# A change to a kernel

A Trainium2 kernel in raw Bass. Each change is traced through the code before it is run; then its result is given, and at the end why.

## The inputs

From the reference program:

~~~python
D_MODEL = 1024
BATCH = 1
SEQ = 256
DEPTH = 2
DEC_BATCH = 8
DEC_SEQ = 4
PAST_LEN = 2048
PAGE_SIZE = 128
N_A_LAYERS = DEPTH // 2
N_B_LAYERS = DEPTH - N_A_LAYERS
N_DENSE = (DEPTH + 1) // 2
N_MOE = DEPTH // 2
CONV_WIDTH = 31
N_HEADS = 16
HEAD_DIM = 64
N_KV_HEADS = 4
GROUP = N_HEADS // N_KV_HEADS
BLOCK = 64
TOP_N = 16
WINDOW = 512
CMP_HIDDEN = 2 * HEAD_DIM
FORCE_SCORE = 1e4
Q_BLOCK = 32
N_BUCKETS = 32
MAX_EXACT = N_BUCKETS // 2
MAX_DISTANCE = 128
D_FF = 2816
N_EXPERTS = 8
TOP_K_EXPERTS = 2
D_FF_EXPERT = 2816
KV_SLOTS = 6
PAGED_SLOTS = 4
EPS = 1e-6
NEG = -1e30
TINY = 1e-30
kernel_name = "yoco_conformer_conv_nsa_decoder_step"
~~~

The reference program's inputs, by name, type and shape:

~~~text
x_prompt: float32 [1, 256, 1024]
x_sample: float32 [8, 4, 1024]
cache_kv: float32 [160, 128, 4, 4, 64]
state_win_kv: float32 [8, 512, 2, 4, 64]
state_conv: float32 [1, 8, 30, 1024]
page_table: int32 [8, 16]
norm_mix: float32 [2, 1024]
norm_ffn: float32 [2, 1024]
norm_kv: float32 [1024]
norm_final: float32 [1024]
conv_w_pw1: float32 [1, 1024, 2048]
conv_b_pw1: float32 [1, 2048]
conv_w_dw: float32 [1, 31, 1024]
conv_b_dw: float32 [1, 1024]
conv_ln_g: float32 [1, 1024]
conv_ln_b: float32 [1, 1024]
conv_w_pw2: float32 [1, 1024, 1024]
conv_b_pw2: float32 [1, 1024]
w_kv: float32 [1024, 1536]
cmp_pos: float32 [2, 64, 64]
cmp_w1: float32 [2, 4096, 128]
cmp_w2: float32 [2, 128, 64]
nsa_w_in: float32 [1, 1024, 1072]
nsa_w_out: float32 [1, 1024, 1024]
rel_bias: float32 [32, 16]
ffn_w_gate: float32 [1, 1024, 2816]
ffn_w_up: float32 [1, 1024, 2816]
ffn_w_down: float32 [1, 2816, 1024]
moe_w_router: float32 [1, 1024, 8]
moe_w_gate: float32 [1, 8, 1024, 2816]
moe_w_up: float32 [1, 8, 1024, 2816]
moe_w_down: float32 [1, 8, 2816, 1024]
~~~

## The kernel

This version passes the check below. Parts that the changes do not touch are left out, as marked.

~~~python
import math
from contextlib import ExitStack
import numpy as np
import concourse.bass as bass
from concourse import mybir
F32 = mybir.dt.float32
I32 = mybir.dt.int32
ALU = mybir.AluOpType
ACT = mybir.ActivationFunctionType
AXX = mybir.AxisListType.X
P = 128
D = 1024
# ... lines 13 to 19 left out
NH, HD, NKV, G = 16, 64, 4, 4
KVC = NKV * HD
# ... lines 22 to 24 left out
NFREE = NBLK - 2
NBK = 32
DFF, FC = 2816, 22
NE = 8
GC = 3 * NH
EPS, NEG, TINY, FORCE = 1e-6, -1e30, 1e-30, 1e4
PAIRS = NB // 2
RING = 5
# ... lines 33 to 40 stand in the diff
    nf = np.maximum(n, 1).astype(np.float32)
    large = 16 + (np.log(nf / 16) / math.log(128 / 16) * 16).astype(np.int32)
    return np.where(n < 16, n, np.minimum(large, NBK - 1))
def constants():
    c = {}
    c["ident"] = np.eye(P)
    c["flip"] = np.eye(P)[::-1]
    y = np.arange(TOE)
    oh = np.zeros((NBK + 1, TOE))
# ... lines 50 to 53 left out
    q = np.arange(TP)
    ohc = np.zeros((NBK, 2, 4, P))
    mc = np.zeros((P, 2, 4))
    for qt in range(2):
        for n in range(4):
            d = q[qt * P:(qt + 1) * P] - (n * BLOCK + BLOCK - 1)
            ohc[bucket(d), qt, n, np.arange(P)] = 1
# ... lines 61 to 63 left out
    r = np.arange(P)
    rb, rh, rt = r // 64, (r // 4) % 16, r % 4
    def onehot(pos):
        m = np.zeros((4, NBK, len(pos)))
        for t in range(4):
            m[t, bucket(PAST + t - pos), np.arange(len(pos))] += 1
            m[t, NBK - 1] -= 1
        return m.reshape(P, -1)
    c["oh_smp"] = np.concatenate([onehot(np.arange(PAST - WIN, PAST)),
                                  onehot(PAST + np.arange(TSN) % TS),
                                  onehot(np.arange(NBLK) * BLOCK + BLOCK - 1)], 1)
    c["last_bucket"] = (np.arange(P) % NBK == NBK - 1).astype(float)[:, None]
    c["own_token"] = (np.arange(P)[:, None] // NBK == np.arange(4)[None]).astype(float)
    kb, kt = np.arange(TSN) // TS, np.arange(TSN) % TS
    mn = np.zeros((P, PAIRS, TSN))
    sel = np.zeros((TSN, PAIRS, P))
    for pr in range(PAIRS):
        mn[:, pr] = np.where((kb[None] == 2 * pr + rb[:, None]) & (kt[None] <= rt[:, None]), 0, NEG)
# ... lines 82 to 84 left out
    c["mask_win"] = np.where(np.arange(4)[None] >= rt[:, None], 0, NEG)
    c["row_head"] = (rh[:, None] == np.arange(16)[None]).astype(float)
    c["row_half"] = (rh[:, None] // 4 % 2 == np.arange(2)[None]).astype(float)
    c["same_kv"] = ((r[:, None] // 16 == r[None] // 16) & (rt[:, None] == rt[None])).astype(float)
    i = np.arange(NFREE)
    c["earlier"] = np.broadcast_to((i[None] < i[:, None]).reshape(1, -1), (P, NFREE * NFREE))
# ... lines 91 to 96 stand in the diff
def build(nc, a, out):
    ctx = ExitStack()
    with ctx:
        sem_names = {}
        def sem(name):
            if name not in sem_names:
                sem_names[name] = ctx.enter_context(nc.semaphore(name))
            return sem_names[name]
        base0 = ctx.enter_context(nc.sbuf_tensor("arena", [P, ARENA // 4], F32))
        cursor = [0]
        def view(off, *shape, parts=P):
            n = int(np.prod(shape))
# ... lines 109 to 115 left out
        def take(*shape, parts=P):
            off = cursor[0]
            cursor[0] += int(np.prod(shape))
            return view(off, *shape, parts=parts)
# ... lines 120 to 194 left out
        edge = take(NFREE)
# ... lines 196 to 200 left out
        biasc = take(2, 4, NH)
        wr = take(KD, NE)
        before = take(P)
# ... lines 204 to 209 stand in the diff
        ohtoe = take(TOE, parts=NBK + 1)
        rel33 = take(NH, parts=NBK + 1)
        ohcp = take(8, P, parts=NBK)
# ... lines 213 to 278 left out
        Ye = take(D)
# ... lines 280 to 297 left out
        rkB = take(3, NE, NE)
        HT = He.rearrange("p a b -> p (a b)")
        key8 = take(NE)
        rank8 = take(NE)
        place = take(2, NE)
        cap8 = take(NE)
        room8 = take(NE)
        sort8 = take(NE, NE)
# ... lines 306 to 314 left out
        Hs = sqflat[:, 0:8 * P].rearrange("p (a c) -> p a c", a=2)
        es = sqflat[:, 8 * P:16 * P].rearrange("p (a c) -> p a c", a=2)
# ... lines 317 to 322 left out
        zero = view(top_l0, D)
# ... lines 324 to 326 left out
        ps = ctx.enter_context(nc.psum_tensor("ps", [P, 8, 512], F32))
        xg_dram = nc.dram_tensor("xg_scratch", [(3 * NE + 2) * P, D], F32, kind="Internal").ap()
        yg_dram = nc.dram_tensor("yg_scratch", [3 * NE * P, D], F32, kind="Internal").ap()
# ... lines 330 to 334 left out
        def cols(w, c0, slot, n=256):
# ... lines 336 to 340 left out
        for j in range(4):
            for half in range(2):
                plan.append(lambda s, c=half * D + j * 256: cols(a["conv_w_pw1"][0], c, s))
        for u in range(11):
            for w in ("ffn_w_gate", "ffn_w_up"):
                plan.append(lambda s, w=w, c=u * 256: cols(a[w][0], c, s))
        for k in range(11):
            plan.append(rows2(a["ffn_w_down"][0], k))
        for j in range(6):
            plan.append(lambda s, c=j * 256: cols(a["w_kv"], c, s))
        def win_slot(s, pr, gg):
            w = a["nsa_w_in"][0]
            v = s.rearrange("p (k g q d) -> p k g q d", k=KD, g=2, q=2)
            return [(v[:, :, g2, q, :], w[:, c0:c0 + HD].rearrange("(k p) n -> p k n", p=P))
                    for q in range(2) for g2 in range(2)
                    for c0 in [512 * pr + 256 * q + HD * (2 * gg + g2)]]
        for pr in range(2):
            for gg in range(2):
                plan.append(lambda s, pr=pr, gg=gg: win_slot(s, pr, gg))
        def wout_slot(s, c0):
            w = a["nsa_w_out"][0][:, c0:c0 + 256].rearrange("(p q g d) n -> p q d g n", p=2, q=2, g=4)
            v = s.rearrange("x (p g n) -> x p g n", p=2, g=4)
            return [(v[64 * q:64 * q + 64, pr], w[pr, q]) for pr in range(2) for q in range(2)]
        for j in range(4):
            plan.append(lambda s, c=j * 256: wout_slot(s, c))
        NPRE = len(plan)
        full = [sem(f"ring_full{s}") for s in range(RING)]
        counts, need = [0] * RING, []
        for g, f in enumerate(plan):
            s = g % RING
            counts[s] += 16 * len(f(ring[:, s, :]))
            need.append((s, counts[s]))
        mfull = [(full[s], counts[s]) for s in range(RING)] + [(sem(f"kv_in{u}"), (PAIRS - 1) * (64 if u < 8 else 32))
                                                              for u in range(0, 10, 2)] + [(sem("kv_first0"), 4 * 64 + 32)]
        M0 = -(-NPRE // RING) * RING
# ... lines 376 to 383 stand in the diff
            def __call__(self, ins):
                self.n += 1
# ... lines 386 to 405 left out
        def kv_unit(eng, page, pr, u):
# ... lines 407 to 412 left out
            elif pr == 1 and u < 5:
                eng.wait_ge(sem("prompt_done"), 1)
            elif pr == 1:
# ... lines 416 to 432 left out
        def _(sp):
            def weights(g0, g1):
                for g in range(g0, g1):
                    if g >= RING:
                        sp.wait_ge(slot_used, g - RING + 1)
# ... lines 438 to 443 left out
            sp.dma_start(pagesI, a["page_table"].rearrange("b n -> (b n)").unsqueeze(0)).then_inc(sem("pt_in"), 16)
# ... lines 445 to 453 left out
            sp.wait_ge(slot_used, 8)
# ... lines 455 to 469 left out
            sp.wait_ge(sem("y_put"), YZERO)
# ... lines 471 to 479 left out
            def expert_slot(e, turn, k):
                slot = mslots[k % MRING]
                if k < 22:
                    w = a["moe_w_up" if k % 2 else "moe_w_gate"][0]
                    c0 = (k // 2) * 256
# ... lines 485 to 491 left out
            def expert_slots(e, turn, k0=0):
                for k in range(k0, 33):
                    last = k - MRING
                    sp.wait_ge(slot_used, turn * EPAD + (M0 + (4 * (last // 4) + 4 if 0 <= last < 20 else last + 1)))
                    expert_slot(e, turn, k)
            def experts(j, turn):
                e = sp.value_load(orderI[0:1, bass.ds(j, 1)], min_val=0, max_val=NE - 1)
                expert_slots(bass.ds(e, 1), turn)
            sp.wait_ge(sem("o_ready"), PAIRS)
            for k in range(MRING):
                if k < RING:
                    sp.wait_ge(slot_used, M0 + k - RING + 1)
# ... lines 504 to 520 left out
        def _(gp):
# ... lines 522 to 552 left out
            nc.gpsimd.memset(zero, 0.0).then_inc(sem("zero_made"), 1)
            gp.wait_ge(sem("zero_made"), 1)
            for b in range(3 * NE + 2):
                gp.dma_start(xg_dram[b * P:(b + 1) * P, :], zero).then_inc(sem("xg_zero"), 16)
            gp.wait_ge(sem("xg_zero"), 26 * 16)
            gp.wait_ge(sem("y_put"), YZERO)
# ... lines 559 to 579 left out
        def _(act):
# ... lines 581 to 613 left out
            for u in range(4):
                act.wait_ge(slot_used, START["pw1"] + 2 * u + 2)
# ... lines 616 to 622 left out
            def hidden_out(b):
                act.wait_ge(sem("cmp_used"), b + 1)
                bk = 2 * (b % 2)
                sc.activation(hid, ps[:, bk:bk + 2, 0:P], ACT.Copy).then_inc(sem("hid_ev"), 1)
# ... lines 627 to 633 left out
            def blocks_out(b):
                act.wait_ge(sem("co_mm"), b + 1)
                sc.activation(kcT[:, :, b, :], ps[:, 5, 0:2 * NBLK].rearrange("p (a b) -> p a b", a=2), ACT.Copy)
                sc.activation(vc[:, b, :], ps[0:NBLK, 5, 256:256 + KVC], ACT.Copy).then_inc(sem("co_ev"), 1)
# ... lines 638 to 640 left out
            for j in range(4):
                q = slice(32 * j, 32 * j + 1)
                ins = sc.activation(pz[q], ps[q, 6:8, 0:P], ACT.Copy)
            ins.then_inc(sem("pz_ready"), 1)
            act.wait_ge(sem("pb_mm"), 1)
            sc.activation(pbias, ps[:, 5, 254:256], ACT.Copy).then_inc(sem("pb_ready"), 1)
# ... lines 647 to 649 left out
            for b in range(1, NB - 1):
                hidden_out(b)
                if b == NB - 2:
                    act.wait_ge(sem("ln_sum"), 1)
                    sc.activation(rstd, ps[:, 6, 0:T], ACT.Copy, scale=1.0 / D).then_inc(sem("ln_mean"), 1)
# ... lines 655 to 659 left out
            for c in range(KD):
                if c % (KD // 2) == 0:
                    act.wait_ge(sem("ln_hat"), 1 + c // (KD // 2))
                sc.activation(xnT[:, c, :], acc[:, c, :], ACT.Silu, scale=vec[:, LNG + c:LNG + c + 1],
# ... lines 664 to 667 left out
                   .then_inc(sem("w1p_in"), 16)
                act.dma_start(w2[:, kvi, :], a["cmp_w2"][kvi]).then_inc(sem("w1p_in"), 16)
            act.wait_ge(sem("pw2_mm"), 4)
# ... lines 671 to 677 stand in the diff
                act.dma_start(dst, a[name].rearrange("p (a b) -> p a b", a=dst.shape[1])).then_inc(sem("in_att"), 16)
            for t in range(4):
                act.dma_start(rel4[32 * t:32 * t + 32, :], a["rel_bias"]).then_inc(sem("in_att"), 16)
            act.dma_start(wgate, a["nsa_w_in"][0][:, D:D + GC].rearrange("(k p) n -> p k n", p=P))\
               .then_inc(sem("in_att"), 16)
            act.dma_start(wr, a["moe_w_router"][0].rearrange("(k p) n -> p k n", p=P)).then_inc(sem("in_att"), 16)
            norm(1)
            hidden_act(NB - 1)
            def tails_out(j):
                act.wait_ge(sem("convo_mm"), j + 1)
                n, bk = (30 if j == 0 else 120), (2, 6, 2)[j]
                sc.activation(convo[0:n, j, :], ps[0:n, bk:bk + 2, :].rearrange("p a b -> p (a b)"), ACT.Copy)\
# ... lines 690 to 694 left out
            for u in range(11):
                act.wait_ge(slot_used, START["ffn"] + 2 * u + 2)
                if u >= 2:
                    act.wait_ge(sem("ffn_ev"), u - 1)
                bk = 4 * (u % 2)
                sc.activation(e0[:, u % 2], ps[:, bk:bk + 2, 0:T], ACT.Silu).then_inc(sem("ffn_exp"), 1)
# ... lines 701 to 708 stand in the diff
            act.wait_ge(sem("toe_ev"), 1)
            act.dma_start(toe_dram, toe).then_inc(sem("toe_out"), 16)
            act.wait_ge(sem("toe_out"), 16)
# ... lines 712 to 714 left out
            for j in range(6):
                act.wait_ge(slot_used, START["kv"] + j + 1)
                bk = 4 * (j % 2)
                sc.activation(kv[:, 0:2, j * KVC:(j + 1) * KVC], ps[:, bk:bk + 2, 0:KVC], ACT.Copy)
                for r in range(4):
                    c0 = j * KVC + r * HD
                    ins = sc.activation(kv[0:TSN, 2, c0:c0 + HD], ps[32 * r:32 * r + 32, bk + 2, 0:HD], ACT.Copy)
# ... lines 722 to 732 left out
            for s in range(2):
                act.wait_ge(sem("kt_mm"), s + 1)
                sc.activation(KT[:, s], ps[:, 4 + 2 * s:6 + 2 * s, 0:T], ACT.Copy).then_inc(sem("kt_ev"), 1)
# ... lines 736 to 740 left out
            for j in range(4):
                act.wait_ge(slot_used, START["win"] + j + 1)
# ... lines 743 to 756 left out
            sc.activation(part, ps[:, 0, 0:P], ACT.Copy).then_inc(sem("pch_ready"), 1)
            act.wait_ge(sem("pcmp_used"), 2)
            sc.activation(chid, ps[:, 1, 0:16], ACT.Silu, bias=pbias[:, 0:1])
            sc.activation(chidV, ps[:, 1, 16:32].rearrange("p (k n) -> p k n", k=NKV).unsqueeze(2).to_broadcast([P, NKV, NH, 4]),
                          ACT.Silu, bias=pbias[:, 1:2]).then_inc(sem("pch_ready"), 1)
# ... lines 762 to 772 left out
            def pa_turned(i):
                w, nk = i % 2, P * (i % 2 + 1)
                act.wait_ge(sem("pa_tr"), i + 2)
                sc.activation(PTp[:, w].rearrange("p (q i) c -> p q (i c)", q=2)[:, :, 0:2 * nk],
                              ps[:, 4:6, 0:2 * nk], ACT.Copy).then_inc(sem("pa_pt"), 1)
# ... lines 778 to 784 left out
            sc.activation(PTc, ps[0:64, 6, 0:2 * P].rearrange("p (a b) -> p a b", a=2), ACT.Copy).then_inc(sem("pa_pt"), 1)
# ... lines 786 to 796 left out
            for pr in range(PAIRS):
# ... lines 798 to 816 left out
                sc.activation(PTn, ps[0:TSN, 4, 0:3 * P].rearrange("p (a b) -> p a b", a=3), ACT.Copy)\
# ... lines 818 to 820 left out
            for t, (t0, n) in enumerate(TILES):
                act.wait_ge(sem("xr_mm"), t + 1)
                bk = 2 * (t % 2)
                sc.activation(Xn[0:n, t, :], ps[0:n, bk:bk + 2, :].rearrange("p a b -> p (a b)"), ACT.Copy)\
# ... lines 825 to 829 left out
            for t, (t0, n) in enumerate(TILES):
                act.wait_ge(sem("hn_mm"), t + 1)
                bk = 2 * (t % 2)
                sc.activation(hN[0:n, t, :], ps[0:n, bk:bk + 2, :].rearrange("p a b -> p (a b)"), ACT.Copy)\
                  .then_inc(sem("hn_ev"), 1)
            def rows_in(n):
                act.wait_ge(sem("xt_mm"), n)
                sc.activation(XeT, ps[:, 0:2, :].rearrange("p a (b c) -> p (a b) c", c=P), ACT.Copy).then_inc(sem("xe_ev"), 1)
            def next_rows(n):
                act.dma_start(XeN, xg_dram[bass.ds(n * P, P), :] if not isinstance(n, int) else xg_dram[n * P:(n + 1) * P, :])\
# ... lines 840 to 844 left out
            def experts(turn):
                for u in range(11):
                    v = turn * 11 + u
                    act.wait_ge(slot_used, turn * EPAD + (M0 + 2 * u + 2))
                    act.wait_ge(sem("gu_ev"), v + 1)
                    sc.activation(ee[:, u % 2], ps[:, 2 + u % 2, 0:2 * P], ACT.Silu).then_inc(sem("gu_exp"), 1)
# ... lines 851 to 899 stand in the diff
                act.wait_ge(sem("summed"), t + 1)
                sc.activation(Gs[0:n, t, 0, :], hN[0:n, t, :], ACT.Square, accum_out=ssq[0:n, t:t + 1])\
# ... lines 902 to 908 left out
        def _(dve):
# ... lines 910 to 977 left out
            every = rstd.unsqueeze(1).to_broadcast([P, KD // 2, T])
# ... lines 979 to 994 left out
            for u in range(11):
                dve.wait_ge(sem("ffn_exp"), u + 1)
                e, bk = e0[:, u % 2], 4 * (u % 2)
                v.tensor_tensor(Hf[:, 2 * u:2 * u + 2, :], e, ps[:, bk + 2:bk + 4, 0:T], ALU.mult)\
                 .then_inc(sem("ffn_ev"), 1)
            dve.wait_ge(slot_used, START["down"] + 11)
            link(v.tensor_tensor(hT, hT, ps[:, :, 0:T], ALU.add))
            dve.wait_ge(sem("in_att"), 25 * 16)
            v.memset(rel33[NBK:NBK + 1, :], NEG)
            v.tensor_tensor(RB.rearrange("p (b h t) -> p b h t", b=2, h=NH),
                            rel4.unsqueeze(1).unsqueeze(3).to_broadcast([P, 2, NH, 4]),
                            ownt.unsqueeze(1).unsqueeze(1).to_broadcast([P, 2, NH, 4]), ALU.mult)\
             .then_inc(sem("rb_ready"), 1)
# ... lines 1008 to 1013 left out
            for kvi in range(2):
                c0 = 80 * kvi
                first, second = (ident[:, c:c + 16].rearrange("p (b k) -> p k b", k=NKV) for c in (c0, c0 + 32))
                ins = v.tensor_tensor(fold[:, kvi, :].rearrange("p (k b) -> p k b", k=NKV), first, second, ALU.add)
# ... lines 1018 to 1022 left out
            link(v.tensor_tensor(biasc, ps[:, 4, 0:8 * NH].rearrange("p (a b c) -> p a b c", a=2, b=4),
                                 mneg.unsqueeze(3).to_broadcast([P, 2, 4, NH]), ALU.add))
# ... lines 1025 to 1034 left out
            for pr in range(PAIRS):
                dve.wait_ge(sem("gs_mm"), PAIRS)
                tmp = small[:, 16:64].rearrange("p (h b) -> p h b", h=NH)
                link(v.tensor_tensor(tmp, ps[:, 6, pr * GC:(pr + 1) * GC].rearrange("p (h b) -> p h b", h=NH),
                                     rowh.unsqueeze(2).to_broadcast([P, NH, 3]), ALU.mult))
# ... lines 1040 to 1049 left out
            def blocks_in():
# ... lines 1051 to 1054 left out
                v.tensor_tensor(Pc, Pc, mc.unsqueeze(3).to_broadcast([P, 2, NH, 4]), ALU.subtract)                 .then_inc(sem("pa_max"), 1)
            def blocks_out():
# ... lines 1057 to 1062 left out
                v.tensor_tensor(Pc, Pc, cs.unsqueeze(3).to_broadcast([P, 2, NH, 4]), ALU.mult).then_inc(sem("pa_p"), 1)
# ... lines 1064 to 1068 left out
            def back(i):
# ... lines 1070 to 1077 left out
                v.tensor_tensor(Sp[:, w, :, :, 0:nk], Sp[:, w, :, :, 0:nk],
                                each.unsqueeze(3).to_broadcast([P, 2, 2, nk]), ALU.mult).then_inc(sem("pa_p"), 1)
# ... lines 1080 to 1098 left out
            def blocks(pr):
# ... lines 1100 to 1102 left out
                v.tensor_reduce(sm[:, 0:1], x, AXX, ALU.max, negate=True).then_inc(sem("sc_max"), 1)
# ... lines 1104 to 1121 left out
            for pr in range(PAIRS):
# ... lines 1123 to 1145 left out
                v.tensor_reduce(sm[:, 4:5], smx[:, 5:7], AXX, ALU.max, negate=True).then_inc(sem("s_max"), 1)
# ... lines 1147 to 1172 left out
            for j in range(4):
                dve.wait_ge(slot_used, START["wout"] + j + 1)
# ... lines 1175 to 1184 left out
            v.tensor_reduce(m8[:, :, 0:1], lg, AXX, ALU.max, negate=True).then_inc(sem("rt_max"), 1)
            si, sj = lg.unsqueeze(3).to_broadcast([P, 3, NE, NE]), lg.unsqueeze(2).to_broadcast([P, 3, NE, NE])
            link(v.tensor_tensor(rkB, sj, si, ALU.is_equal))
            for t in range(3):
                ins = v.tensor_tensor(rkB[:, t], rkB[:, t], earl8.rearrange("p (a b) -> p a b", a=NE), ALU.mult)
            v.tensor_tensor(rkA, sj, si, ALU.is_gt)
            link(v.memset(small[:, 6:7], 0.0))
            link(v.tensor_tensor(rkA, rkA, rkB, ALU.add))
            link(v.tensor_reduce(rk8, rkA, AXX, ALU.add))
            v.tensor_scalar(mk8, rk8, 2.0, None, ALU.is_lt).then_inc(sem("mk_ready"), 1)
            dve.wait_ge(sem("mk_ready"), 1)
            v.memset(cap8[:, 0:1], float(P))
            v.memset(place[:, :, 0:1], 0.0)
            link(v.memset(pfx, 0.0))
            dve.wait_ge(sem("pfx_mm"), 1)
            v.tensor_copy(pfx[:, 0:2, :], ps[:, 5, 0:16].rearrange("p (t e) -> p t e", t=2))
            link(v.tensor_copy(pfx[0:TSN, 2, :], ps[0:TSN, 5, 16:24]))
# ... lines 1202 to 1223 stand in the diff
            link(v.tensor_tensor(place[:, 0], place[:, 1], cap8, ALU.add))
            link(v.tensor_tensor(far[:, 0], far[:, 0], far[:, 1], ALU.add))
            link(v.tensor_tensor(pfx, pfx, place[:, 0].unsqueeze(1).to_broadcast([P, 3, NE]), ALU.add))
            link(v.tensor_tensor(pfx, pfx, far[:, 0], ALU.add))
            for j in range(2):
                ins = v.tensor_scalar(pick[:, :, j, :], rk8, float(j), None, ALU.is_equal)
            link(ins)
            gath = rkA.rearrange("p t a b -> p t (a b)")[:, :, 0:2 * NE].rearrange("p t (j e) -> p t j e", j=2)
            link(v.tensor_tensor(gath, pick, pfx.unsqueeze(2).to_broadcast([P, 3, 2, NE]), ALU.mult))
            link(v.tensor_reduce(rid, gath, AXX, ALU.add))
            v.tensor_copy(ridI, rid.rearrange("p t j -> p (t j)")).then_inc(sem("rid_ready"), 1)
            row = place[0:1, 1]
            link(v.tensor_tensor(sort8[0:1], row.unsqueeze(1).to_broadcast([1, NE, NE]),
                                 erow[0:1].unsqueeze(2).to_broadcast([1, NE, NE]), ALU.is_equal))
            link(v.tensor_tensor(sort8[0:1], sort8[0:1], erow[0:1].unsqueeze(1).to_broadcast([1, NE, NE]), ALU.mult))
            link(v.tensor_reduce(order8[0:1], sort8[0:1], AXX, ALU.add))
# ... lines 1240 to 1242 left out
            link(v.tensor_reduce(m8[:, :, 1:2], pe8, AXX, ALU.add))
            link(v.reciprocal(m8[:, :, 1:2], m8[:, :, 1:2]))
            link(v.tensor_tensor(comb, pe8, m8[:, :, 1:2].to_broadcast([P, 3, NE]), ALU.mult))
            link(v.tensor_tensor(pick, pick, comb.unsqueeze(2).to_broadcast([P, 3, 2, NE]), ALU.mult))
            link(v.tensor_reduce(wgt, pick, AXX, ALU.add))
            link(v.tensor_tensor(key8, ps[:, 5, 24:32], cap8, ALU.subtract))
            link(v.tensor_reduce(flagf, key8, AXX, ALU.max))
            v.tensor_scalar(flag, flagf, 0.0, None, ALU.is_gt).then_inc(sem("flag_ready"), 1)
            def experts(e, turn):
                for u in range(11):
                    g = turn * 11 + u
                    dve.wait_ge(sem("gu_exp"), g + 1)
                    x, bk = ee[:, u % 2], 2 + u % 2
                    if u == 0:
                        dve.wait_ge(slot_used, turn * EPAD + M0)
                    v.tensor_tensor(He[:, 2 * u:2 * u + 2, :], x,
# ... lines 1259 to 1277 stand in the diff
                with dve.Fori(1, 3, 1) as r:
                    with dve.Fori(0, NE, 1) as e:
                        turn = r * NE + e
                        experts(e, turn)
# ... lines 1282 to 1297 left out
        def _(pe):
# ... lines 1299 to 1345 left out
            def gated(name, g0, units, first, second):
                for u in range(units):
# ... lines 1348 to 1350 left out
                    for j, off in enumerate((first, second)):
# ... lines 1352 to 1354 left out
                        ins.then_inc(slot_used, 1)
# ... lines 1356 to 1359 left out
            def hidden(b, d0, d1):
                if d0 == 0:
                    name, before = ("cmp_in0", 0) if b == 0 else ("cmp_inB", b // 2) if b % 2 else ("cmp_inA", b // 2 - 1)
                    pe.wait_ge(sem(name), (before + 1) * NPG * 16)
# ... lines 1364 to 1455 left out
            for k in range(11):
                w = slot(START["down"] + k).rearrange("p (k n) -> p k n", k=2)
                for kk in range(2):
                    for c in range(KD):
                        ins = mm(ps[:, c, 0:T], w[:, kk, c * P:(c + 1) * P], Hf[:, 2 * k + kk, :],
                                 start=(k == 0 and kk == 0), stop=(k == 10 and kk == 1))
                ins.then_inc(slot_used, 1)
            norm_sums(2, acc)
            pe.wait_ge(sem("in_att"), 25 * 16)
            pe.wait_ge(sem("rb_ready"), 1)
            mm(ps[0:NH, 3, 0:TOE], rel33, ohtoe, start=True, stop=True).then_inc(sem("toe_mm"), 1)
            for j in range(8):
                mm(ps[:, 4, j * NH:(j + 1) * NH], ohcp[:, j, :], rel33[0:NBK, :], start=True, stop=True)
            mm(ps[:, 5, 0:1], RB, lastb, start=True, stop=True).then_inc(sem("bias_mm"), 1)
            fresh.append(("norm_out", 2 * KD))
            for j in range(6):
# ... lines 1472 to 1486 left out
                ins.then_inc(slot_used, 1)
            pe.wait_ge(sem("kv_ev"), 6)
            for s in range(2):
                for pr in range(2):
                    for t, (t0, n) in enumerate(TILES):
                        c0 = (2 + 2 * s) * KVC + pr * P
                        ins = tr(ps[:, 4 + 2 * s + pr, t0:t0 + n], kv[0:n, t, c0:c0 + P], ident[0:n, 0:n])
                ins.then_inc(sem("kt_mm"), 1)
            pe.wait_ge(sem("xq_ready"), 1)
            for j in range(4):
# ... lines 1497 to 1502 left out
                ins.then_inc(slot_used, 1)
# ... lines 1504 to 1570 left out
            def pv(i):
# ... lines 1572 to 1579 left out
                for br in range(2):
                    for kt in range(qt + 1):
                        for q in range(2):
                            c0 = (3 + 2 * br) * KVC + (2 * pr + q) * HD
# ... lines 1584 to 1616 left out
            def ktr(pr, u):
# ... lines 1618 to 1624 left out
                for a2 in range(2):
                    for n in range(4):
                        c0 = k0 + n * KVC + a2 * P
# ... lines 1628 to 1707 left out
            for j in range(4):
# ... lines 1709 to 1711 left out
                ins.then_inc(slot_used, 1 if j < 3 else 1 + M0 - NPRE)
# ... lines 1713 to 1751 left out
            def eslot(turn, k):
                filled, first = mfull[k % MRING]
                pe.wait_ge(filled, turn * 48 + (first + 16 * (k // MRING + 1)))
                return mslots[k % MRING]
            def experts(turn):
                pe.wait_ge(sem("xe_ev"), turn + 1)
                for u in range(11):
                    pe.wait_ge(sem("gu_ev"), turn * 11 + (u + 1))
                    bk = 2 + u % 2
                    for j in range(2):
                        w = cols_view(eslot(turn, 2 * u + j))
                        for c in range(2):
                            dst = ps[:, bk, (2 * j + c) * P:(2 * j + c + 1) * P]
                            for k in range(KD):
                                ins = mm(dst, w[:, k, c * P:(c + 1) * P], XeT[:, k, :], start=(k == 0), stop=(k == KD - 1))
                        ins.then_inc(slot_used, 1)
                rows_in(turn + 2)
                pe.wait_ge(sem("y_ev"), turn + 1)
                pe.wait_ge(sem("gu_ev"), turn * 11 + 13)
                for k in range(11):
                    w = eslot(turn, 22 + k).rearrange("p (k n) -> p k n", k=2)
                    for kk in range(2):
                        for c in range(2):
                            ins = mm(ps[:, 4 + c, :], He[:, 2 * k + kk, :], w[:, kk, 512 * c:512 * (c + 1)],
                                     start=(k == 0 and kk == 0), stop=(k == 10 and kk == 1))
                    ins.then_inc(slot_used, 1 if k < 10 else 1 + EPAD - 33)
            pe.wait_ge(sem("hn_ev"), 3)
# ... lines 1779 to 1785 stand in the diff
                    pe.wait_ge(sem("gu_ev"), turn * 11 + (u + 3))
# ... lines 1787 to 1798 stand in the diff
                    return HT[:, c0:c0 + 32]
                pe.wait_ge(sem("xe_ev"), turn + 1)
                for u in range(11):
# ... lines 1802 to 1804 left out
                    for k in range(KD):
                        for j in range(4):
# ... lines 1807 to 1825 stand in the diff
                                ins = mm(ps[quarter(j), bk, 2 * P:4 * P], XeT[:, k, quarter(2)], (held, pair)[r][m][:, k, :],
                                         start=(k == 0), stop=(k == KD - 1), skip_group_check=True)
                        ins.then_inc(slot_used, 3)
                rows_in(turn + 2)
                pe.wait_ge(sem("y_ev"), turn + 1)
                for k in range(11):
                    if k == 1:
                        columns_out(10)
                    if k in (0, 10):
# ... lines 1835 to 1852 stand in the diff
                with pe.Fori(1, 3, 1) as r:
                    with pe.Fori(0, NE, 1) as e:
                        experts(r * NE + e)
# ... lines 1856 to 1874 left out
~~~

## The check

Each version is built for the chip and then run in the instruction-level simulator with its race detector on. The run must end, and the outputs must be finite and agree with the reference within bounds. A version can fail by a data race, a semaphore race, a deadlock, NaN or inf, wrong values, a read of memory that it has not written, or a refusal by the build. The simulator fills memory that was never written with NaN and refuses most reads of bytes that still belong to an earlier tile. The race detector takes semaphore waits and drains, with what follows from them, as order. Queue order serves between TensorE's matmuls and transposes, except in the row-tile case below; on another engine it does not order a compute instruction's write after an earlier compute instruction's read, whatever the distance. It also counts as data races, when nothing orders them, two engines on one PSUM bank and 32-partition quadrant, reads included; two matmuls from different row tiles of one tiling mode into one bank and quadrant; and two Pool instructions in which different Q7 cores both read or both write the same 16 partitions, the cores being counted from each operand's start partition. A wait on an engine's compute instruction covers its earlier compute instructions. Most reads of SBUF or PSUM bytes last written under another tensor's name are refused, padding included.

## Change 1, to the kernel above

~~~diff
--- before.py
+++ after.py
@@ -33,8 +33,12 @@
 SLOT = 2048
 EPAD = 33
 MRING = 11
-CAP = P - 32
-YZERO = 21 * 16
+CAPS = (128, 64, 128, 96, 96, 128, 96, 64)
+SMALL = [j for j in range(NE) if CAPS[j] < P]
+YZERO = (16 + len(SMALL)) * 16
+YPUT = [YZERO]
+for _c in CAPS:
+    YPUT.append(YPUT[-1] + 16 * (3 if _c == P else _c // 32))
 TOE = 2 * P + P - 1
 def bucket(dist):
     n = np.maximum(dist, 0)
@@ -91,6 +95,9 @@
     c["rank_edge"] = np.broadcast_to((i - (NFREE - 1 - (TOPN - 3))).reshape(1, -1), (P, NFREE))
     c["before"] = (np.arange(P)[:, None] < np.arange(P)[None]).astype(float)
     c["earlier8"] = np.broadcast_to((np.arange(8)[None] < np.arange(8)[:, None]).reshape(1, -1), (P, 64))
+    others = sorted(range(1, NE), key=lambda j: (-CAPS[j], j))
+    ranks = np.concatenate([np.arange(NE - 1), [P * j for j in others], [CAPS[j] for j in others]])
+    c["places"] = np.broadcast_to(ranks[None], (P, 3 * (NE - 1)))
     c["expert_row"] = np.broadcast_to(P * np.arange(NE)[None], (P, NE))
     c = {k: np.ascontiguousarray(v, np.float32) for k, v in c.items()}
     return c
@@ -204,6 +211,7 @@
         flip = take(P)
         earl8 = take(64)
         erow = take(NE)
+        ranked = take(3, NE - 1)
         assert cursor[0] * 4 <= ARENA
         C1 = CC - 2900
         cursor[0] = C1
@@ -376,8 +384,12 @@
         START = dict(pw1=0, ffn=8, down=30, kv=41, win=47, wout=51)
         assert START["wout"] + 4 == NPRE
         slot_used = sem("slot_used")
-        HROW = [(4 if u % 2 else 3 if u == 10 else 2) * P for u in range(11)]
-        HCOL = [(384 * (u // 2) + 128 * (u % 2), 384 * (u // 2) + 128 * (u % 2) + HROW[u] // 2) for u in range(11)]
+        def hrow(ng, u):
+            return P * (2 if ng == 2 else 4 if u % 2 else 3 if u == 10 else 2)
+        def hcol(ng, u):
+            return 128 * u if ng == 2 else 384 * (u // 2) + 128 * (u % 2)
+        def y_before(turn):
+            return YPUT[turn] if isinstance(turn, int) else turn * 48 + (YPUT[NE] - 48 * NE)
         class Link:
             def __init__(self, eng, name):
                 self.eng, self.sem, self.n, self.off = eng, sem(name), 0, None
@@ -671,7 +683,7 @@
             for dst, name in [(ohs, "oh_smp"), (lastb, "last_bucket"), (ownt, "own_token"), (maskw, "mask_win"),
                               (rowh, "row_head"), (rowhalf, "row_half"), (samekv, "same_kv"), (flip, "flip"),
                               (ohtoe, "oh_toe"), (rel33[0:NBK, :], "rel_bias"),
-                              (before, "before"), (earl8, "earlier8"), (erow, "expert_row"), (edge, "rank_edge")]:
+                              (before, "before"), (earl8, "earlier8"), (erow, "expert_row"), (ranked.rearrange("p a b -> p (a b)"), "places"), (edge, "rank_edge")]:
                 act.dma_start(dst, a[name]).then_inc(sem("in_att"), 16)
             for dst, name in [(maskn, "mask_new"), (rowt, "row_token"), (earlier, "earlier"), (ohcp, "oh_cmp_p"),
                               (maskc, "mask_cmp_p")]:
@@ -701,8 +713,8 @@
             act.wait_ge(sem("zero_made"), 1)
             for b in range(NE, 3 * NE):
                 act.dma_start(yg_dram[b * P:(b + 1) * P, :], zero).then_inc(sem("y_put"), 16)
-            for b in (1, 2, 4, 5, 7):
-                act.dma_start(yg_dram[b * P + CAP:(b + 1) * P, :], zero[0:P - CAP]).then_inc(sem("y_put"), 16)
+            for b in SMALL:
+                act.dma_start(yg_dram[b * P + CAPS[b]:(b + 1) * P, :], zero[0:P - CAPS[b]]).then_inc(sem("y_put"), 16)
             norm(2)
             act.wait_ge(sem("toe_mm"), 1)
             sc.activation(toe, ps[0:NH, 3, 0:TOE], ACT.Copy).then_inc(sem("toe_ev"), 1)
@@ -851,49 +863,48 @@
                 rows_in(turn + 2)
                 next_rows(turn + 2)
                 act.wait_ge(slot_used, turn * EPAD + (M0 + 33))
-                act.wait_ge(sem("y_put"), turn * 48 + YZERO)
+                act.wait_ge(sem("y_put"), y_before(turn))
                 sc.activation(Ye, ps[:, 4:6, :].rearrange("p a b -> p (a b)"), ACT.Copy).then_inc(sem("y_ev"), 1)
                 act.wait_ge(sem("y_ev"), turn + 2)
                 for r0, n in ((0, 48), (48, 48), (96, 32)):
                     act.dma_start(yg_dram[bass.ds(turn * P + r0, n), :], Ye[r0:r0 + n, :]).then_inc(sem("y_put"), 16)
-            def fewer(n, turn):
+            def fewer(n, turn, ng):
                 def columns_in(u):
-                    c0, c1 = HCOL[u]
+                    c0, cn = hcol(ng, u), hrow(ng, u) // 2
                     act.wait_ge(sem("ht_mm"), n * 11 + (u + 1))
-                    sc.activation(HT[:, c0:c1], ps[:, 7, 64:64 + c1 - c0], ACT.Copy).then_inc(sem("ht_ev"), 1)
+                    sc.activation(HT[:, c0:c0 + cn], ps[:, 7, 64:64 + cn], ACT.Copy).then_inc(sem("ht_ev"), 1)
                 for u in range(11):
                     if u:
                         columns_in(u - 1)
-                    act.wait_ge(slot_used, turn * EPAD + (M0 + (2 * u + 2 if u % 2 or u == 10 else 2 * u + 1)))
+                    act.wait_ge(slot_used, turn * EPAD + (M0 + (2 * u + 1 if ng == 3 and u % 2 == 0 and u < 10 else 2 * u + 2)))
                     act.wait_ge(sem("gu_ev"), turn * 11 + (u + 1))
-                    sc.activation(es[64:, u % 2, 0:HROW[u]], ps[0:64, 2 + u % 2, 0:HROW[u]], ACT.Silu)\
+                    sc.activation(es[64:, u % 2, 0:hrow(ng, u)], ps[0:64, 2 + u % 2, 0:hrow(ng, u)], ACT.Silu)\
                       .then_inc(sem("gu_exp"), 1)
                 rows_in(turn + 2)
                 next_rows(turn + 2)
                 columns_in(10)
                 act.wait_ge(slot_used, turn * EPAD + (M0 + 33))
-                act.wait_ge(sem("y_put"), turn * 48 + YZERO)
-                y = Ye[:, 0:3 * 256].rearrange("p (g c) -> p g c", g=3)
-                sc.activation(y, ps[:, 4:7, 0:256], ACT.Copy).then_inc(sem("y_ev"), 1)
+                act.wait_ge(sem("y_put"), y_before(turn))
+                y = Ye[:, 0:ng * 256].rearrange("p (g c) -> p g c", g=ng)
+                sc.activation(y, ps[:, 4:4 + ng, 0:256], ACT.Copy).then_inc(sem("y_ev"), 1)
                 act.wait_ge(sem("y_ev"), turn + 2)
-                for g in range(3):
+                for g in range(ng):
                     act.dma_start(yg_dram[bass.ds(turn * P + 32 * g, 32), :].rearrange("t (j c) -> j t c", j=4), y[:, g, :])\
                        .then_inc(sem("y_put"), 16)
-            with act.Fori(0, 2, 1) as h:
-                experts(h * 3)
-                with act.Fori(0, 2, 1) as s:
-                    fewer(h * 2 + s, h * 3 + (s + 1))
-            experts(6)
-            fewer(4, 7)
+            for j in range(NE):
+                if CAPS[j] == P:
+                    experts(j)
+                else:
+                    fewer(SMALL.index(j), j, CAPS[j] // 32)
             act.wait_ge(sem("flag_ready"), 1)
             over = act.value_load(flag[0:1, 0:1], min_val=0, max_val=1)
             with act.If(over):
                 with act.Fori(1, 3, 1) as r:
                     with act.Fori(0, NE, 1) as e:
                         experts(r * NE + e)
-                act.wait_ge(sem("y_put"), YZERO + 3 * NE * 48)
+                act.wait_ge(sem("y_put"), YPUT[NE] + 2 * NE * 48)
                 act.wait_ge(sem("xe_in"), (3 * NE + 2) * 16)
-            act.wait_ge(sem("y_put"), YZERO + NE * 48)
+            act.wait_ge(sem("y_put"), YPUT[NE])
             act.wait_ge(sem("xe_in"), (NE + 2) * 16)
             act.sem_inc(sem("y_all"), 1)
             for t, (t0, n) in enumerate(TILES):
@@ -1202,22 +1213,20 @@
             count = ps[:, 5, 24:32]
             link(v.scalar_tensor_tensor(out=key8, in0=count, scalar=float(NE * P), in1=erow, op0=ALU.mult, op1=ALU.subtract))
             others = slice(1, NE)
-            order = sort8[:, others, others]
-            link(v.tensor_tensor(order, key8[:, others].unsqueeze(1).to_broadcast([P, NE - 1, NE - 1]),
-                                 key8[:, others].unsqueeze(2).to_broadcast([P, NE - 1, NE - 1]), ALU.is_gt))
-            r7, c7, k7, first, second = (x[:, others] for x in (rank8, cap8, key8, place[:, 0], place[:, 1]))
-            link(v.tensor_reduce(r7, order, AXX, ALU.add))
-            v.tensor_scalar(c7, r7, 2.0, float(P - CAP), ALU.is_lt, ALU.mult)
-            v.tensor_scalar(second, r7, 0.0, 4.0, ALU.is_equal, ALU.mult)
-            v.tensor_scalar(k7, r7, 1.0, 6.0, ALU.is_equal, ALU.mult)
-            link(v.scalar_tensor_tensor(out=first, in0=r7, scalar=4.0, in1=r7, op0=ALU.is_ge, op1=ALU.add))
-            v.tensor_scalar(c7, c7, float(CAP), None, ALU.add)
-            v.tensor_tensor(k7, k7, second, ALU.add)
-            link(v.scalar_tensor_tensor(out=first, in0=r7, scalar=6.0, in1=first, op0=ALU.is_ge, op1=ALU.add))
+            order, key7 = sort8[:, others, others], key8[:, others]
+            link(v.tensor_tensor(order, key7.unsqueeze(1).to_broadcast([P, NE - 1, NE - 1]),
+                                 key7.unsqueeze(2).to_broadcast([P, NE - 1, NE - 1]), ALU.is_gt))
+            link(v.tensor_reduce(rank8[:, others], order, AXX, ALU.add))
+            link(v.tensor_tensor(order, rank8[:, others].unsqueeze(2).to_broadcast([P, NE - 1, NE - 1]),
+                                 ranked[:, 0].unsqueeze(1).to_broadcast([P, NE - 1, NE - 1]), ALU.is_equal))
+            picked = rkB.rearrange("p t a b -> p (t a b)")[:, 0:2 * (NE - 1) ** 2].rearrange("p (i a b) -> p i a b", i=2, a=NE - 1)
+            for i in range(2):
+                ins = v.tensor_tensor(picked[:, i], order, ranked[:, 1 + i].unsqueeze(1).to_broadcast([P, NE - 1, NE - 1]), ALU.mult)
+            link(ins)
+            v.tensor_reduce(cap8[:, others], picked[:, 1], AXX, ALU.add)
+            link(v.tensor_reduce(place[:, 1, others], picked[:, 0], AXX, ALU.add))
             v.tensor_scalar(room8, cap8, -1.0, float(NE * P), ALU.mult, ALU.add)
-            link(v.scalar_tensor_tensor(out=first, in0=first, scalar=-1.0, in1=k7, op0=ALU.add, op1=ALU.add))
             link(v.tensor_tensor(pfx, pfx, cap8.unsqueeze(1).to_broadcast([P, 3, NE]), ALU.subtract))
-            link(v.tensor_scalar(place[:, 1], place[:, 0], float(P), None, ALU.mult))
             link(v.tensor_scalar(far[:, 1], pfx, float(P), float((NE - 1) * P), ALU.is_ge, ALU.mult))
             link(v.scalar_tensor_tensor(out=far[:, 0], in0=pfx, scalar=0.0, in1=room8.unsqueeze(1).to_broadcast([P, 3, NE]),
                                         op0=ALU.is_ge, op1=ALU.mult))
@@ -1259,19 +1268,18 @@
                                     ps[:, bk, 2 * P:].rearrange("p (a b) -> p a b", a=2), ALU.mult)\
                      .then_inc(sem("gu_ev"), 1)
             link(v.memset(Hs[0:64], 0.0))
-            def fewer(n, turn):
+            def fewer(n, turn, ng):
                 for u in range(11):
                     dve.wait_ge(sem("gu_exp"), turn * 11 + (u + 1))
                     if u >= 2:
                         dve.wait_ge(sem("ht_mm"), n * 11 + (u - 1))
-                    v.tensor_tensor(Hs[64:, u % 2, 0:HROW[u]], es[64:, u % 2, 0:HROW[u]], ps[64:, 2 + u % 2, 0:HROW[u]],
+                    v.tensor_tensor(Hs[64:, u % 2, 0:hrow(ng, u)], es[64:, u % 2, 0:hrow(ng, u)], ps[64:, 2 + u % 2, 0:hrow(ng, u)],
                                     ALU.mult).then_inc(sem("gu_ev"), 1)
-            with dve.Fori(0, 2, 1) as h:
-                experts(h, h * 3)
-                with dve.Fori(0, 2, 1) as s:
-                    fewer(h * 2 + s, h * 3 + (s + 1))
-            experts(2, 6)
-            fewer(4, 7)
+            for j in range(NE):
+                if CAPS[j] == P:
+                    experts(j, j)
+                else:
+                    fewer(SMALL.index(j), j, CAPS[j] // 32)
             dve.wait_ge(sem("flag_ready"), 1)
             over = dve.value_load(flag[0:1, 0:1], min_val=0, max_val=1)
             with dve.If(over):
@@ -1779,7 +1787,7 @@
             rows_in(1)
             pe.sem_inc(sem("y_ev"), 1)
             pe.sem_inc(sem("gu_ev"), 2)
-            def fewer(n, turn):
+            def fewer(n, turn, ng):
                 def quarter(j):
                     return slice(32 * j, 32 * j + 32)
                 def columns_out(u):
@@ -1787,12 +1795,14 @@
                     if u:
                         pe.wait_ge(sem("ht_ev"), n * 11 + u)
                     tr(ps[:, 7, 0:P], Hs[:, u % 2, 0:P], ident)
-                    for b in range(1, HROW[u] // P):
+                    for b in range(1, hrow(ng, u) // P):
                         ins = tr(ps[:, 7, 64 + 64 * b:2 * 64 + 64 * b], Hs[64:, u % 2, b * P:(b + 1) * P], ident[64:, 64:])
                     ins.then_inc(sem("ht_mm"), 1)
                 def rows(g, u, kk):
                     c0 = 384 * (u // 2)
-                    if u == 10:
+                    if ng == 2:
+                        c0 = 128 * u + 64 * kk + 32 * g
+                    elif u == 10:
                         c0 += 64 * kk + 32 * g if g < 2 else 2 * 64 + 32 * kk
                     else:
                         c0 += 2 * 64 * (u % 2) + 64 * kk + 32 * g if g < 2 else 4 * 64 + 64 * kk + 32 * (u % 2)
@@ -1807,19 +1817,21 @@
                             m, g = divmod(j, 2)
                             ins = mm(ps[quarter(j), bk, 0:2 * P], XeT[:, k, quarter(g)], pair[m][:, k, :], start=(k == 0),
                                      stop=(k == KD - 1), skip_group_check=True)
-                    if u % 2 == 0 and u < 10:
+                    if ng == 2:
+                        ins.then_inc(slot_used, 2)
+                    elif u % 2 == 0 and u < 10:
                         ins.then_inc(slot_used, 1)
                         held = pair
                     if u:
                         columns_out(u - 1)
-                    if u == 10:
+                    if ng == 3 and u == 10:
                         for k in range(KD):
                             for j in range(4):
                                 m, h = divmod(j, 2)
                                 ins = mm(ps[quarter(j), bk, 2 * P:3 * P], XeT[:, k, quarter(2)], pair[m][:, k, h * P:(h + 1) * P],
                                          start=(k == 0), stop=(k == KD - 1), skip_group_check=True)
                         ins.then_inc(slot_used, 2)
-                    elif u % 2:
+                    elif ng == 3 and u % 2:
                         for k in range(KD):
                             for j in range(4):
                                 m, r = divmod(j, 2)
@@ -1835,18 +1847,17 @@
                         pe.wait_ge(sem("ht_ev"), n * 11 + (10 if k == 0 else 11))
                     w = eslot(turn, 22 + k).rearrange("p (k n) -> p k n", k=2)
                     for kk in range(2):
-                        for g in range(3):
+                        for g in range(ng):
                             for j in range(4):
                                 ins = mm(ps[quarter(j), 4 + g, 0:256], rows(g, k, kk),
                                          w[:, kk, 256 * j:256 * (j + 1)], start=(k == 0 and kk == 0), stop=(k == 10 and kk == 1),
                                          skip_group_check=True)
                     ins.then_inc(slot_used, 1 if k < 10 else 1 + EPAD - 33)
-            with pe.Fori(0, 2, 1) as h:
-                experts(h * 3)
-                with pe.Fori(0, 2, 1) as s:
-                    fewer(h * 2 + s, h * 3 + (s + 1))
-            experts(6)
-            fewer(4, 7)
+            for j in range(NE):
+                if CAPS[j] == P:
+                    experts(j)
+                else:
+                    fewer(SMALL.index(j), j, CAPS[j] // 32)
             pe.wait_ge(sem("flag_ready"), 1)
             over = pe.value_load(flag[0:1, 0:1], min_val=0, max_val=1)
             with pe.If(over):
~~~

### Trace

1. The hunks in order.
- Constants: `CAP` becomes the tuple `CAPS`, plus `SMALL` and `YPUT`. `YZERO` is now computed.
- Host data: new `places`, [P, 21].
- SBUF: new `ranked = take(3, NE - 1)`, 84 bytes per partition.
- Helpers: `hrow`, `hcol` and `y_before` replace `HROW` and `HCOL`.
- ScalarE loads: one more `(ranked..., "places")` entry in the list that increments `in_att`.
- Zero fill of `yg_dram` runs over `SMALL` (`y_put`).
- ScalarE experts: thresholds from `y_before`; `fewer` takes `ng`; the first eight turns are unrolled.
- VectorE routing: ranks are turned into places and capacities by one-hot tables in `sort8` and `rkB`.
- VectorE experts and TensorE experts: `ng` variants in banks 2 to 7, with `slot_used`, `ht_mm`, `ht_ev`.

2. Counts of `y_put`. `SMALL` = [1, 3, 4, 6, 7], so `YZERO` = 21*16 = 336, which matches the 16 full blocks plus 5 tails. `YPUT` = 336, 384, 416, 464, 512, 560, 608, 656, 688. Turn 1 has ng=2 and issues two DMAs (32), turn 2 three (48), turn 7 two (32). For a register turn the value is `turn * 48 + 304`; turn 8 gives 688, turn 9 gives 736. The final overflow wait is 688 + 768. All agree with the increments.

3. Host table. Sorting 1..7 by (-CAPS, j) gives [2, 5, 3, 4, 6, 1, 7]. Places are 256, 640, 384, 512, 768, 128, 896 and capacities 128, 128, 96, 96, 96, 64, 64. Rank 0 is the fullest expert, since `order[i, j]` counts keys above key i. Keys are count*1024 - 128e, all distinct, so the ranks are a permutation and each one-hot row has a single 1.

4. VectorE routing hazards. `order` is rewritten after `link` on the rank reduction. `picked` covers 98 of the 192 floats of `rkB`, whose last printed reader (the `rkA` sum) is linked. `cap8` is reduced before `place[:, 1, others]`, and the link on the latter covers both. `room8` then reads `cap8`, and the linked `pfx` subtraction covers `room8` before `far[:, 0]` reads it. `place[:, :, 0:1]` and `cap8[:, 0:1]` were set to 0 and 128 and linked through the `pfx` memset. A token past capacity goes to base + 1024 + (pos - cap), and `flag` compares count with `cap8`, so the overflow turns still run.

5. The ng=2 turn, `slot_used`: 11 units of 2 plus 11 down slots make 33 = `EPAD`. ScalarE waits on M0+2u+2: u=0 gives M0+2, u=10 gives M0+22. SP's threshold of 4 after slots 0 to 3 is reached after u=1.

6. The ng=2 columns. `hrow` is 256; the two transposes put the wanted halves at bank 7 columns 64:128 and 128:192, and `columns_in` copies 64:192 to `HT` at 128u. `rows` reads 128u+64kk+32g: u=0 starts at 0, u=5 at 640, and u=10 ends at 1408, inside 2816. `held` is not read when ng=2. Outputs use banks 4 and 5, and `Ye[:, 0:512]` matches. For turn 1 rows 64 to 127 are zeroed by the tail fill.

7. Space for `ranked`: 84 bytes, guarded by `assert cursor[0] * 4 <= ARENA`. The value of `ARENA` is left out, so the total cannot be formed.

8. Who guarantees that `ranked` has landed? Its DMA increments `in_att`, so the DMAs on that semaphore are counted. First list before the change: ohs, lastb, ownt, maskw, rowh, rowhalf, samekv, flip, ohtoe, rel33, before, earl8, erow, edge = 14. Second list: maskn, rowt, earlier, ohcp, maskc = 5. `rel4` adds 4, `wgate` 1, `wr` 1. The sum is 25, or 400 increments, exactly the 25*16 of both waits.

9. After the change the first list has 15 entries, and the sum is 26, or 416. The waits stand outside the diff: `dve.wait_ge(sem("in_att"), 25*16)` and `pe.wait_ge(sem("in_att"), 25 * 16)`. Could queue order make 400 mean "the first 25"? The Trainium skill's DMA page, on why a DMA increments its semaphore by 16, says a DMA runs on up to 16 engines that finish independently and that an intermediate value does not tell which bytes have landed. It also says completion is not FIFO per issuing engine. So 400 can be met by many subsets of the 416 increments.

10. Is there a wait between these DMAs on ScalarE that would order them? The printed lines from the first loop through `wr` hold none; all 26 are in flight together. The last issued is `wr`, the router weights. Some of the 26 may be missing when VectorE passes the wait and writes `rel33[NBK:...]`, or when TensorE reads `rel33`, `ohtoe` and `ohcp`. No printed line waits for 416, and an `in_att` wait in a left-out line cannot repair the 400 waits already met ambiguously.

11. Which report comes first? The 400 waits on both engines precede every read they guard, and each is by itself a wait that different increments can meet. The unordered reads of the loaded constants follow from it and could be reported as data races instead. The routing arithmetic and turn schedule give no other fault; the unseen arena limit remains only a possibility.

12. Forecast: the added 26th load leaves both `in_att` waits at 25*16 of a possible 26*16, on every schedule. A semaphore race is expected first, with a data race on the loaded constants as the nearest alternative.

Verdict before the run: it fails with a semaphore race (chance of passing: 4 in 100).

### Result

The version failed with a semaphore race.

~~~text
SemaphoreRace: DVE (I-6029) waits for semaphore $181 in_att >= 400, which can be met by Activation (I-4278) (incremented it to 16), Activation (I-4279) (incremented it to 32), Activation (I-4280) (incremented it to 48), Activation (I-4281) (incremented it to 64), Activation (I-4282) (incremented it to 80), Activation (I-4283) (incremented it to 96), Activation (I-4284) (incremented it to 112), Activation (I-4285) (incremented it to 128), Activation (I-4286) (incremented it to 144), Activation (I-4287) (incremented it to 160), Activation (I-4288) (incremented it to 176), Activation (I-4289) (incremented it to 192), Activation (I-4290) (incremented it to 208), Activation (I-4291) (incremented it to 224), Activation (I-4292) (incremented it to 240), Activation (I-4293) (incremented it to 256), Activation (I-4294) (incremented it to 272), Activation (I-4295) (incremented it to 288), Activati
~~~

## Trying a fix

Step 9 of the trace found this fault: `ranked` makes 26 loads, so VectorE's `in_att >= 400` (I-6029) can be met by 25 of 26 ScalarE loads, as the cut message begins to list. Both printed waits, VectorE's and TensorE's, must count 416.

~~~diff
--- before.py
+++ after.py
@@ -1011,5 +1011,5 @@
             dve.wait_ge(slot_used, START["down"] + 11)
             link(v.tensor_tensor(hT, hT, ps[:, :, 0:T], ALU.add))
-            dve.wait_ge(sem("in_att"), 25 * 16)
+            dve.wait_ge(sem("in_att"), 26 * 16)
             v.memset(rel33[NBK:NBK + 1, :], NEG)
             v.tensor_tensor(RB.rearrange("p (b h t) -> p b h t", b=2, h=NH),
@@ -1470,5 +1470,5 @@
                 ins.then_inc(slot_used, 1)
             norm_sums(2, acc)
-            pe.wait_ge(sem("in_att"), 25 * 16)
+            pe.wait_ge(sem("in_att"), 26 * 16)
             pe.wait_ge(sem("rb_ready"), 1)
             mm(ps[0:NH, 3, 0:TOE], rel33, ohtoe, start=True, stop=True).then_inc(sem("toe_mm"), 1)
~~~

The 15 + 5 + 4 + 1 + 1 loads add exactly 416, so each wait now needs every increment and covers `ranked`, `wr` and the rest. No load waits on VectorE or TensorE, so no cycle arises. The main risks are another `in_att` wait in a left-out line and a fault in the new routing or the two-group turns that the race hid. The printed counts and table arithmetic there agree, so a pass is likely. Chance of passing: 88 in 100.

The patched version passed the check.

The pass confirms the 416 total and that no `in_att` fault remains for the check; the pair of hunks was tested together, and the patched version was not run on a chip. It cures the fault and keeps the whole change, but gives up starting VectorE and TensorE work before `ranked` lands. "must count 416" is too strong: `ranked` on its own semaphore, awaited before routing, would leave 400 right. "No load waits on VectorE or TensorE" is false: `act.wait_ge(sem("pw2_mm"), 4)` precedes them, though that work is earlier.

## Why change 1 failed

The rule is that a wait on a shared DMA semaphore shows that one particular load has landed only when every increment that it does not count is ordered after the wait, or after the increments that it counts. The 26 loads here have no such order, so the wait has to count them all. The Trainium skill's DMA page gives the ground, as step 9 says. Before the change the waits stood at the full total.

A chip is exposed too. The DMA page allows a wait short of the total to pass with bytes still stale, so `rel4` or `ohcp` could be read early. How often that would happen was not run.

The trace in hindsight. Steps 8 and 9 decided the case, and their counts hold.

Step 4 is false where it says "A token past capacity goes to base + 1024 + (pos - cap)". That holds only while pos - cap is below 128; from 128 on, `far[:, 1]` adds another (NE - 1) * P = 896, giving base + 1920 + (pos - cap).

Step 7 rested on the left-out `ARENA`. The patched version keeps `ranked`, so the build accepts the space. Its pass also bears out, for the inputs simulated, the routing arithmetic and the turn counts. The data race that step 11 allowed as an alternative was not the one reported.

To carry over. When a change adds a DMA to a group that shares one completion semaphore, recount every increment and compare the total with each wait on every engine, including waits outside the diff; a wait short of the total does not show which load has landed, unless each increment left out is ordered after the wait or after the increments that it counts.
